# A change to a kernel

A Trainium2 kernel in raw Bass. Each change is traced through the code before it is run; then its result is given, and at the end why.

## The inputs

From the reference program:

~~~python
D_MODEL = 2048
BATCH = 1
SEQ = 256
DEPTH = 1
CHUNK = 64
Q_BLOCK = 128
N_BRANCH = 3
D_RNN = D_MODEL // 2
N_RNN_BLOCKS = 8
RNN_BLOCK = D_RNN // N_RNN_BLOCKS
CONV_WIDTH = 4
LRU_C = 8.0
N_HEADS = 8
HEAD_DIM = 128
D_ATTN = N_HEADS * HEAD_DIM
D_POOL = D_MODEL // 2
POOL_WINDOWS = (2, 4, 8, 16)
N_POOL_GROUPS = 4
POOL_GROUP = D_POOL // N_POOL_GROUPS
D_FF = ((-(-8 * D_MODEL // 3) + 255) // 256) * 256
NORM_EPS = 1e-6
IN_SIZES = (D_RNN, D_RNN, D_ATTN, D_ATTN, D_ATTN, N_HEADS, D_POOL, N_BRANCH * D_MODEL)
D_IN = D_RNN * 2 + D_ATTN * 3 + N_HEADS + D_POOL + N_BRANCH * D_MODEL
MIX_DIM = D_MODEL
RWKV_HEAD = 64
RWKV_DIM = MIX_DIM // 2
RWKV_HEADS = RWKV_DIM // RWKV_HEAD
RWKV_DECAY_LORA = max(32, int(round(1.8 * RWKV_DIM ** 0.5 / 32)) * 32)
RWKV_AAA_LORA = max(32, int(round(1.8 * RWKV_DIM ** 0.5 / 32)) * 32)
RWKV_MV_LORA = max(32, int(round(0.6 * RWKV_DIM ** 0.5 / 32)) * 32)
RWKV_GN_EPS = RWKV_HEAD * 1e-5
RWKV_L2_EPS = 1e-12
GDN_HEAD = 128
def setup_inputs(seed=0):
    out = dict(first_inputs(seed))
    for name, value in second_inputs(seed + 1).items():
        if name != "x":
            out[name + "_2"] = value
    return out
def setup_inputs(seed=0):
    import zlib
    import numpy as np
    out = dict(_drawn_inputs(seed))
    spreads = {}
    factors = {'b_rg': 37.67,
     'b_ig': 23.467,
     'rwkv_w_up_2': 8.0,
     'rwkv_a0_2': 3.591,
     'rwkv_k_k_2': 11.164,
     'rwkv_k_a_2': 2.701,
     'rwkv_r_k_2': 3.451,
     'rwkv_ln_w_2': 2.86,
     'rwkv_ln_b_2': 8.0,
     'gdn_norm_w_2': 3.067}
    for name, (base, spread) in spreads.items():
        noise = np.random.default_rng([zlib.crc32(name.encode()), seed]).standard_normal(out[name].shape)
        drawn = base * np.exp(spread * noise) if base else spread * noise
        out[name] = __import__('jax').numpy.asarray(drawn.astype(out[name].dtype))
    for name, factor in factors.items():
        out[name] = (out[name] * factor).astype(out[name].dtype)
    return out
~~~

## The kernel

This version passes the check below. Parts that the changes do not touch are left out, as marked.

~~~python
from contextlib import ExitStack
import concourse.bass as bass
from concourse import mybir
F32 = mybir.dt.float32
F32R = mybir.dt.float32r
ALU = mybir.AluOpType
ACT = mybir.ActivationFunctionType
AX_X = mybir.AxisListType.X
P = 128
T = 256
D = 2048
KT = D // P
NT = 8
# ... lines 14 to 23 left out
    def __init__(self, before, strips, bodies, sources, ends=None):
# ... lines 25 to 48 left out
def build(nc, a, out):
    ctx = ExitStack()
    with ctx:
        base = -(-nc.sbuf_base // 64) * 64
        RING, XO, HHO, HLO, HO = base, base + 48 * KB, base + 64 * KB, base + 80 * KB, base + 96 * KB
# ... lines 54 to 70 left out
        def bank(b):
            return psum[:, b, :]
# ... lines 73 to 107 left out
        ident = const("ident", [P, P])
        pair_at = const_at[0]
        ones = const("ones", [P, P])
# ... lines 111 to 180 left out
        def slot(name, off, shape=(NT, T)):
            return at(name, [P, *shape], off)
        R0, R1, R2, R3, R4, R5 = (RING + 8 * KB * n for n in range(6))
        w_upa = slot("w_up_a_up", TO + 16 * KB, (1024,))
        w_gu = slot("g_up", TO + 24 * KB, (2, 1024))
        lp = slot("lora", TO + 8 * KB, (3, T))
        lpd = slot("lora_shift", TO + 11 * KB, (3, T))
        spare = proj2[:, 40:48, :]
        Rw, Kw, Vw = proj2[:, 0:8, :], proj2[:, 8:16, :], proj2[:, 16:24, :]
        ld, reset = slot("log_decay", TO), spare
        cum, a_lr = slot("cum_decay", TO + 8 * KB), slot("a_rate", TO + 16 * KB)
        kk, rw_tmp, bonus = slot("kk", HO), slot("rw_scratch", HO + 8 * KB), slot("bonus", HHO + 8 * KB)
        gate_made = slot("rwkv_gate_made", TO + 24 * KB)
        AR = at("a_tilde_r", [P, 2, NT, T], HLO)
        at_f, Rt = AR[:, 0, :, :], AR[:, 1, :, :]
        bt_f = Rw
        gate2 = slot("rwkv_gate", R3)
        UNITS = (32, 64)
        at_tok, bt_tok = slot("a_tokens", R2, (2, 1024)), slot("b_tokens", R4, (2, 1024))
        kt_tok, v_tok2 = slot("k_tokens", HO, (2, 1024)), slot("v_tokens2", HHO, (2, 1024))
        gram = slot("rw_gram", TO, (4, *UNITS))
        nt_r, akt, rbt, rkt = (gram[:, k, :, :] for k in range(4))
        x_r = slot("rw_x", HO + 8 * KB, UNITS)
        GRAMS = [(cp, kind, g) for cp in range(2) for kind, g in (("b", 0), ("b", 1), ("x", 0), ("k", 0), ("k", 1))]
        GRAM_BANKS = (0, 2, 4, 6, 0, 2, 4, 6, 2, 6)
        xt_r, z_r = slot("rw_xt", R0, UNITS), slot("rw_z", R1, UNITS)
        z1, wt = slot("rw_z1", R5, UNITS), slot("rw_wt", WO + 8 * KB, (NT, T))
        u_tok, state = slot("rw_u", WO, (1024,)), slot("rwkv_state", WO + 4 * KB, (NT, 64))
        y_rw = Vw
        gn_sq = slot("gn_squares", R5)
        cv = proj2[:, 24:40, :]
        gn = [at(f"gdn_small{n}", [2 * H, T], HO + 8 * KB + KB * n) for n in range(8)]
        kk_rows, l2_rows = at("kk_rows", [64, T], ones_at), at("l2_rows", [64, T], ones_at)
        kk_rows_r, l2_rows_r = at("kk_rows_r", [64, T], row_sums_at, F32R), at("l2_rows_r", [64, T], row_sums_at, F32R)
        UP = slice(32, 64)
        l2s = slot("gdn_l2", TO + 16 * KB, (8, T))
        x_g, aqk = slot("gd_x", HLO, (16, P)), slot("gd_aqk_t", TO + 8 * KB, (16, P))
        nt_g, xt_g = slot("gd_nt", HO + 8 * KB, (16, P)), slot("gd_xt", TO + 16 * KB, (16, P))
        GU = (16, 64)
        x_gc, xt_gc = slot("gd_x_chunks", TO + 4 * KB, GU), slot("gd_xt_chunks", R2, GU)
        z_gc, z_low = slot("gd_z_chunks", TO, GU), slot("gd_z_lower", HLO + 8 * KB, GU)
        v_beta = slot("gd_v_beta", WO + 8 * KB, (16, P))
        k_bg, k_g = slot("gd_k_beta_g", HHO, (NT, P)), slot("gd_k_g", HHO + 4 * KB, (NT, P))
        q_g, s_g = slot("gd_q_g", TO + 24 * KB, (NT, P)), slot("gd_state", TO + 28 * KB, (NT, P))
        u_g = slot("gd_u", HLO, (16, P))
        w_g, v_new = slot("gd_w_t", HLO + 8 * KB, (NT, P)), slot("gd_v_new", HLO + 12 * KB, (NT, P))
        o_g, o_sq = slot("gd_o", HO + 8 * KB), slot("gd_o_sq", TO)
        z_sig = slot("gd_z_sig", R1)
        def hc(x):
            h = 2 * (x % 8) + x // 8
            return slice(64 * h, 64 * h + 64)
        def hr(x):
            return slice(64 * (x // 8), 64 * (x // 8) + 64)
        def bc(m, n):
            return m[:].unsqueeze(1).to_broadcast([P, n, P])
# ... lines 236 to 242 stand in the diff
                "gd_u1", "gd_u2", "gd_u3", "gd_w", "gd_s", "gd_ws", "gd_o0", "gd_o1", "gd_o2", "gd_o3", "gd_o_sum", "gd_o_bc0", "gd_o_bc1"],
            "scalar": ["lora_tok", "lora_act", "gd_beta", "gd_expA", "ld_out", "a_out", "g_out", "gd_eg_rows", "kk_sq", "gd_tok_exp",
# ... lines 245 to 251 stand in the diff
        made = {e: 0 for e in STEPS}
        def step(name):
            e, k = step_of[name]
            made[e] += 1
            assert made[e] == k, name
            return step_sem[e]
        def at_step(name):
            e, k = step_of[name]
            return step_sem[e], k
        sems = {}
        def S(name):
            if name not in sems:
                sems[name] = sem(name)
            return sems[name]
        landed = [sem(f"chunk_landed{s}") for s in range(4)]
        hi_ready, lo_ready = sem("chunk_hi_ready"), sem("chunk_lo_ready")
        chunks_used, strips_out = sem("chunks_used"), sem("strips_evacuated")
        par_landed = sem("params_landed")
        consts = sem("constants_built")
        x_piece = [sem(f"x_landed{q}") for q in range(4)]
        g_landed, g_turned, g_ready = sem("g_mix_landed"), sem("g_mix_transposed"), sem("g_mix_ready")
        par_turned, par_ready, x_ready = sem("params_transposed"), sem("params_ready"), sem("x_ready")
        n_turned, n_u, n_sq, n_hi, n_diag, n_sum, n_mean, n_root, h_ready = (
            sem(f"norm_{x}") for x in ("transposed", "gained", "squared", "hi", "rstd_diag", "rstd_rows", "mean", "root", "split"))
        first_half_used, scaled_act = sem("first_token_half_used"), sem("final_scaled_scalar")
        gain_landed, xg_ready, final_scaled = sem("gain_row_landed"), sem("x_gained"), sem("final_scaled")
        ffn_silu, ffn_up, ffn_turned, rows_read, col_ready = (
            sem(x) for x in ("ffn_silu", "ffn_up", "ffn_transposed", "rstd_rows_read", "rstd_col_ready"))
        y2_parts, y2_hi, y2_made = sem("y2_split"), sem("y2_hi"), sem("y2_made")
        merged_hi, y_hi = sem("merged_hi"), sem("y_hi")
        mw_landed, mix_tables = sem("mixer_weights_landed"), sem("mixer_tables_built")
        f_logits = sem("f_logits_summed")
        sp_abs, sp_exp = sem("softplus_abs"), sem("softplus_exp")
        pool_in, pool_mm = sem("pooled_ready"), sem("pool_product")
        conv_u, gates_mm, r_sig, i_sig = sem("conv_u"), sem("lru_gate_products"), sem("lru_r"), sem("lru_i")
        lru_a, lru_th, lru_sq, lru_var, lru_root = (sem(f"lru_{x}") for x in ("decay", "tanh", "decay_squared", "variance", "input_scale"))
        gelu_sq, gelu_arg, gelu_sig = sem("gelu_squared"), sem("gelu_argument"), sem("gelu_sigmoid")
        f_rows = sem("f_rows")
        sc_mm, sc_max, sc_exp, sc_p, sc_t, sc_pt, sc_o, sc_y = (
            sem(f"attn_{x}") for x in ("scores", "max", "exp", "probs", "transposed", "probs_t", "product", "out"))
        y_ready, merged_ready = sem("y_split"), sem("merged_split")
        merged_sum, merged_turned, ffn_hi = sem("merged_added"), sem("merged_transposed"), sem("ffn_hi")
        pool_out, lru_iu, lam_ready = sem("pool_out"), sem("lru_gated_input"), sem("lambda_ready")
        ffn_sig, ffn_split = sem("ffn_sigmoid"), sem("ffn_split")
        out_stored = sem("out_stored")
        chain = {k: sem(f"{k}_order") for k in ("vector", "scalar", "gpsimd", "tensor")}
        w_in = a["w_in"][0].rearrange("(k p) n -> p k n", p=P)
        def sl(w, k, c):
            return w[:, CK * k:CK * k + CK, bass.ds(c, CN)]
        def h_rhs(kt):
            return Hh[:, kt, :], Hl[:, kt, :]
        def mixed_rhs(n):
            return lambda kt: (Mh[:, kt, :], Ml[n][:, kt, :])
        SLOT = (5, 0, 1, 2, 3, 4)
        in1 = Gemm(None, [(4, h_rhs)] * 2, 6,
# ... lines 307 to 364 left out
        def _(sp):
# ... lines 366 to 370 left out
            sp.wait_ge(*at_step("rows_cleared"))
# ... lines 372 to 464 left out
        def _(gp):
            settle = settler(gp, "gpsimd")
            gp.memset(rows[1][:], 0.0).then_inc(step("rows_cleared"), 1)
            gp.memset(ident[:], 0.0)
            gp.memset(low_rows[:], 0.0)
            gp.memset(causal[:], 0.0)
            settle(gp.memset(ones[:], 1.0))
            gp.affine_select(out=ident[:], in_=ident[:], compare_op=ALU.not_equal, fill=1.0, base=0,
# ... lines 473 to 484 left out
                                        pattern=pattern, channel_multiplier=cm))
            settle(gp.affine_select(out=low_rows[:], in_=low_rows[:], compare_op=ALU.is_ge, fill=-1.0, base=47, pattern=[[0, 1]],
                                    channel_multiplier=-1))
            gp.affine_select(out=low_rows[0:32, :], in_=low_rows[0:32, :], compare_op=ALU.is_ge, fill=-1.0, base=15, pattern=[[0, 1]],
                             channel_multiplier=-1)
            sel_rows = sel[0:2 * H, :]
            settle(gp.memset(sel_rows, 1.0))
            keep(sel_rows, 0, [[1, 8 * P]], -64)
            gp.affine_select(out=sel_rows, in_=sel_rows, compare_op=ALU.is_ge, fill=0.0, base=63, pattern=[[-1, 8 * P]],
                             channel_multiplier=64).then_inc(mix_tables, 1)
            gp.wait_ge(ffn_split, FF // CN)
            for m in (head_ones, hsel):
                settle(gp.memset(m[:], 1.0))
            twice = lambda m: m[:].rearrange("p n (m r) -> p n m r", m=2)
            settle(gp.affine_select(out=twice(hsel), in_=twice(hsel), compare_op=ALU.is_ge, fill=0.0, base=0,
                                    pattern=[[P, NT], [0, 2], [-64, 2 * H]], channel_multiplier=1))
            settle(gp.affine_select(out=twice(hsel), in_=twice(hsel), compare_op=ALU.is_ge, fill=0.0, base=63,
                                    pattern=[[-P, NT], [0, 2], [64, 2 * H]], channel_multiplier=-1))
            keep(head_ones, 0, [[-CH, P // CH], [0, CH]], 1)
            keep(head_ones, CH - 1, [[CH, P // CH], [0, CH]], -1)
            def chunk_mask(m, first):
                n64 = [[0, CH]]
                for n in range(6):
                    s = 2 ** n
                    keep(m[:, n, :], -s - first, [[-s, CH // s], [0, s]], 1)
                    keep(m[:, n, :], 2 * s - 1 + first, [[2 * s, CH // (2 * s)], [0, 2 * s]], -1)
                keep(m[:, 6, :], -1 + first, [[1, CH]], -1)
                keep(m[:, 6, :], -first, [[-2, CH // 2], [0, 2]], 1)
                keep(m[:, 7, :], -1 + first, [[1, CH]], -1)
                keep(m[:, 8, :], first, [[1, CH]], -1)
                keep(m[:, 9, :], first, [[1, CH]], -1)
                keep(m[:, 9, :], -first, [[-1, CH]], 1)
                for n in range(10):
                    if first:
                        keep(m[:, n, :], -first, n64, 1)
                    else:
                        keep(m[:, n, :], CH - 1, n64, -1)
            settle(gp.memset(chunk_masks[:], 1.0))
            chunk_mask(chunk_masks, 0)
            gp.wait_ge(chunks_used, dn1.end)
            settle(gp.memset(chunk_masks_upper[:], 1.0))
            chunk_mask(chunk_masks_upper, CH)
            gp.tensor_tensor(chunk_masks[:], chunk_masks[:], chunk_masks_upper[:], ALU.add).then_inc(step("masks_built"), 1)
            gp.wait_ge(rows_read, 2)
            settle(gp.memset(hsel_pair[:], 1.0))
            settle(gp.affine_select(out=twice(hsel_pair), in_=twice(hsel_pair), compare_op=ALU.is_ge, fill=0.0, base=0,
                                    pattern=[[-2, NT], [0, 2], [1, 2 * H]], channel_multiplier=0))
            gp.affine_select(out=twice(hsel_pair), in_=twice(hsel_pair), compare_op=ALU.is_ge, fill=0.0, base=1,
                             pattern=[[2, NT], [0, 2], [-1, 2 * H]], channel_multiplier=0).then_inc(step("pair_built"), 1)
            gp.wait_ge(*at_step("r_shifted"))
            settle(gp.memset(reset, 1.0))
            gp.memset(reset.rearrange("p k (c t) -> p (k c) t", t=CH)[:, :, 0:1], 0.0).then_inc(step("reset_built"), 1)
            gp.wait_ge(*at_step("rk_sum"))
            centre = head_ones
            settle(gp.tensor_scalar(centre[:], centre[:], -1.0 / 64, None, ALU.mult))
# ... lines 540 to 545 stand in the diff
                last = gp.tensor_copy(x[:], bcc(chunk_eye, 32))
            last.then_inc(step("eyes_made"), 1)
            gp.wait_ge(S("rw_gram"), 20)
            gp.memset(state[:], 0.0).then_inc(S("rw_state"), 1)
            for half in range(2):
                hs = slice(4 * half, 4 * half + 4)
                for o, g, base, cm in ((0, x_g, -1, 1), (1, aqk, 0, -1)):
                    v = g[:].rearrange("p (c h) n -> p c h n", c=2)[:, :, hs, :]
                    gp.wait_ge(S("gd_gam"), 2 * half + o + 1)
                    gp.affine_select(out=v, in_=v, compare_op=ALU.is_ge, fill=0.0, base=base, pattern=[[0, 2], [0, 4], [-cm, P]],
                                     channel_multiplier=cm).then_inc(S("gd_gam_masked"), 1)
            gp.wait_ge(S("gd_gam_masked"), 4)
            gp.wait_ge(S("rw_y_mm"), 4)
            gp.memset(xt_g[64:P, :, 0:64], 0.0).then_inc(S("gd_xt_cleared"), 1)
            gp.wait_ge(S("gd_xt_cleared"), 1)
            for half in range(2):
                n = slice(4 * half, 4 * half + 4)
                gp.wait_ge(S("gn_m"), half + 1)
                if half:
                    gp.wait_ge(S("gn_b"), 1)
                gp.tensor_tensor(y_rw[:, n, :], y_rw[:, n, :], bonus[:, n, :], ALU.add).then_inc(S("gn_b"), 1)
        @block.tensor
        def _(pe):
            mm, tr = nc.tensor.matmul, nc.tensor.transpose
            def turn_x(q, s, x):
                for k in range(4):
                    for t in range(2):
                        last = tr(pair(s)[:, k, t * P:(t + 1) * P], x[:, t, (4 * q + k) * P:(4 * q + k + 1) * P], ident[:])
                last.then_inc(n_turned, 1)
            pe.wait_ge(consts, 2)
            pe.wait_ge(g_landed, 16)
            tr(bank(0)[:, 0:KT], g_rows[:], ident[0:KT, 0:KT]).then_inc(g_turned, 1)
            def first_turn(q):
                pe.wait_ge(x_piece[q], 16)
                wait(pe, n_u, q - 1)
                turn_x(q, 2 + q % 2, X)
            def turn_params():
                pe.wait_ge(n_u, 4)
                pe.wait_ge(par_landed, 16 * (sum(len(g) for g in groups) + 10))
# ... lines 585 to 592 stand in the diff
                    last = mm(bank(7)[:, t * P:(t + 1) * P], ones[:], rstd_diag[:, t, :], start=(t == 0), stop=True,
                              skip_group_check=True)
                last.then_inc(n_sum, 1)
            def product(g, i, j, acc, rhs, start, stop):
                pe.wait_ge(lo_ready, g.chunk(i, j) + 1)
                wh, wl = hi[j % g.hi], lo[j % g.ring]
                for f in range(4):
                    for k in range(CK):
                        xh, xl = rhs(k)
                        c = slice(f * P, (f + 1) * P)
                        mm(acc[:, f, :], wh[:, k, c], xh, start=(start and k == 0 and f % 2 == 0),
                           stop=False, skip_group_check=True)
                        mm(acc[:, f, :], wl[:, k, c], xh, start=False, stop=False, skip_group_check=True)
                        last = mm(acc[:, f, :], wh[:, k, c], xl, start=False,
                                  stop=(stop and k == CK - 1), skip_group_check=True)
                last.then_inc(chunks_used, 1)
            def product_tokens(g, i, j, acc, lhs, start, stop):
                pe.wait_ge(lo_ready, g.chunk(i, j) + 1)
                wh, wl = hi[j % g.hi], lo[j % g.ring]
                for t in range(2):
                    for k in range(CK):
                        xh, xl = lhs(k)
                        c = slice(t * P, (t + 1) * P)
                        mm(acc[:, t, :], xh[:, c], wh[:, k, :], start=(start and k == 0), stop=False, skip_group_check=True)
                        mm(acc[:, t, :], xh[:, c], wl[:, k, :], start=False, stop=False, skip_group_check=True)
                        last = mm(acc[:, t, :], xl[:, c], wh[:, k, :], start=False, stop=(stop and k == CK - 1),
                                  skip_group_check=True)
                last.then_inc(chunks_used, 1)
            def body(g, i, parts=None, n_norm=0, last_turn=None):
                j = 0
                for s, (n, rhs) in enumerate(g.strips):
                    wait(pe, strips_out, g.strip(i, s) - 1)
                    for c in range(n):
                        if parts is not None and s == 0:
                            pe.wait_ge(parts, 4 * n_norm + c + 1)
                        product(g, i, j, pair(s % 2), lambda k: rhs(CK * c + k), c == 0, c == n - 1)
                        if parts is not None and s == 0 and last_turn and c in last_turn:
                            last_turn[c]()
                        if parts is not None and s == 0 and c == n - 1:
                            rstd_rows(n_norm // 2)
                        j += 1
            def turn_merged(n):
                pe.wait_ge(merged_sum, 2 * n + 2)
                wait(pe, merged_ready, n - 1)
                for k in range(4):
                    for t in range(2):
                        last = tr(pair(2 + n % 2)[:, k, t * P:(t + 1) * P], gated[:, t, k * P:(k + 1) * P], ident[:])
                last.then_inc(merged_turned, 1)
            def merge_body(i):
                j = 0
                for s, (n, rhs) in enumerate(mer.strips):
                    pe.wait_ge(strips_out, mer.strip(i, s) - 1)
                    if i == 0 and s in (1, 5):
                        pe.wait_ge(y_ready, 2 if s == 1 else 3)
                    for c in range(n):
# ... lines 648 to 653 left out
            def turn_ffn(n_parts):
                pe.wait_ge(ffn_up, n_parts)
                for k in range(4):
                    for t in range(2):
                        last = tr(pair(2)[:, k, t * P:(t + 1) * P], act_up[:, t, k * P:(k + 1) * P], ident[:])
# ... lines 659 to 805 left out
            q, kk = proj[:, 2 * NT:3 * NT, :], proj[:, 3 * NT:4 * NT, :]
            def scores(h):
# ... lines 808 to 814 left out
                for t in range(2):
                    n, o = (t + 1) * P, t * P
                    dst = s[:, t * P:t * P + n]
                    mm(dst, q[:, h, o:o + P], kk[:, h, 0:n], start=(t == 0), stop=False, skip_group_check=True)
# ... lines 819 to 821 left out
            def turn(h):
                pe.wait_ge(sc_p, h + 1)
                wait(pe, sc_pt, h)
                for b in range(3):
                    last = tr(bank(6)[:, b * P:(b + 1) * P], probs[:, h % 2, b * P:(b + 1) * P], ident[:])
# ... lines 827 to 859 left out
            def lora_turn():
                pe.wait_ge(*at_step("lora_tok"))
                for t in range(2):
                    for o, c0, c1 in ((bank(6)[:, 0:T], 0, P), (bank(6)[:, T:2 * T], P, 2 * P), (bank(7)[0:32, 0:T], 2 * P, 288),
                                      (bank(7)[0:2 * H, T:2 * T], 288, 304), (bank(4)[0:2 * H, 0:T], 304, 320)):
                        last = tr(o[:, t * P:(t + 1) * P], lora_tok[:, t, c0:c1], ident[:])
# ... lines 866 to 898 left out
            def token_scalars():
# ... lines 900 to 902 left out
                once = ident[0:2 * H, 0:2 * H].rearrange("p (h r) -> p h r", r=2)[:, :, 0]
# ... lines 904 to 909 left out
            def in2_body(i):
                j = 0
                for s in range(2):
                    wait(pe, strips_out, in2.strip(i, s) - 1)
                    for c in range(4):
# ... lines 915 to 933 left out
                        if i == 3 and j == 0:
                            pe.wait_ge(*at_step("masks_built"))
# ... lines 936 to 945 left out
                        if i == 5 and j == 4:
                            pe.wait_ge(*at_step("rw_bonus"))
                            pe.wait_ge(*at_step("gd_sq"))
                            pe.wait_ge(*at_step("pair_built"))
# ... lines 950 to 953 left out
            pe.wait_ge(*at_step("l2_rows"))
            over_heads(4, l2_rows_r[UP, :]).then_inc(step("l2_bc"), 1)
            pe.wait_ge(strips_out, in2.sbase + in2.ns * in2.bodies)
            pe.wait_ge(*at_step("kw_made"))
            for cp in range(2):
                tk = slice(cp * P, (cp + 1) * P)
                for m, src in enumerate((ld, bt_f, Kw, Vw)):
                    if cp:
                        pe.wait_ge(S("rw_kv_tok_out" if m >= 2 else "rw_ab_tok_out"), m % 2 + 1)
                    elif m == 2:
                        pe.wait_ge(*at_step("gd_qk"))
                    if m == 3 and not cp:
                        pe.wait_ge(*at_step("centre_made"))
                    for n in range(NT):
                        o = bank(2 * m + n // 4)[:, (n % 4) * P:(n % 4 + 1) * P]
                        if m < 3:
                            last = tr(o, src[:, n, tk], ident[:])
# ... lines 971 to 973 left out
            pe.wait_ge(*at_step("rw_fm"))
# ... lines 975 to 1081 left out
            for g in range(4):
# ... lines 1083 to 1092 left out
                if g >= 2:
                    if g == 3:
                        pe.wait_ge(S("gd_nt_out"), 2)
                    for b in range(2):
                        for u in range(4):
                            last = tr(bank(6 + b)[:, u * P:(u + 1) * P], x_g[:, 8 * (g - 2) + 4 * b + u, :], ident[:])
                        last.then_inc(step(f"gd_nt{2 * (g - 2) + b}"), 1)
                wait(pe, S("rw_y_out"), 2 * (g - 1))
                for x in by_turns:
                    n = x % 8
                    last = mm(bank(c)[hr(x), n * 64:(n + 1) * 64], state[hr(x), n, :], Rt[hr(x), n, tc], start=(n == 0), stop=False,
# ... lines 1104 to 1135 left out
            def turn_v(m):
# ... lines 1137 to 1139 left out
                for u in range(4):
                    last = tr(bank(3 - m % 2)[:, u * P:(u + 1) * P], cv[:, 8 + 4 * (m % 2) + u, (m // 2) * P:(m // 2 + 1) * P], ident[:])
                last.then_inc(step(f"gd_v_t{m}"), 1)
            def turn_k(c):
                pe.wait_ge(S("gd_v_beta"), 3 + c)
                for u in range(4):
                    last = tr(bank(3 - c)[:, u * P:(u + 1) * P], cv[:, 4 + u, c * P:(c + 1) * P], ident[:])
# ... lines 1147 to 1260 left out
        def _(act):
# ... lines 1262 to 1276 left out
            def chunks(g, i, j0, j1):
                for j in range(j0, j1):
                    act.wait_ge(landed[j % g.ring], g.landed(i, j))
                    wait(act, chunks_used, g.chunk(i, j) - g.hi + 1)
                    A(hi[j % g.hi][:], raw[j % g.ring][:], ACT.Copy).then_inc(hi_ready, 1)
# ... lines 1282 to 1483 left out
            act.wait_ge(*at_step("lora_mm"))
            act.wait_ge(rows_read, 2)
            for t in range(2):
                A(lora_tok[:, t, 0:288], bank(4 + t)[:, 0:288], ACT.Copy, scale=rcol[:, t:t + 1])
                last = A(lora_tok[:, t, 288:320].rearrange("p (m r) -> p m r", r=2),
                         bank(4 + t)[:, 288:LC].unsqueeze(2).to_broadcast([P, 2 * H, 2]), ACT.Copy, scale=rcol[:, t:t + 1])
            last.then_inc(step("lora_tok"), 1)
            chunks(in2, 1, 4, 7)
            act.wait_ge(*at_step("lora_in"))
            A(lp[0:64, 0, :], lp[0:64, 0, :], ACT.Tanh)
            A(lp[:, 1, :], lp[:, 1, :], ACT.Sigmoid)
            A(lp[0:32, 2, :], lp[0:32, 2, :], ACT.Sigmoid).then_inc(step("lora_act"), 1)
            A(gb[:], gb[:], ACT.Sigmoid).then_inc(step("gd_beta"), 1)
            chunks(in2, 1, 7, 8)
            sp_e(2, gn[1][:])
            A(alog[:], alog[:], ACT.Exp).then_inc(step("gd_expA"), 1)
            def rate(dst, bias, got, done):
                act.wait_ge(*at_step(got))
                for n in range(NT):
                    last = A(dst[:, n, :], bank(4 + n // 2)[:, (n % 2) * T:(n % 2 + 1) * T], ACT.Sigmoid, bias=pcol(bias, n))
                last.then_inc(step(done), 1)
            chunks(in2, 2, 0, 2)
            rate(ld, "rwkv_w0_2", "zw_mm", "ld_out")
            chunks(in2, 2, 2, 4)
            rate(a_lr, "rwkv_a0_2", "za_mm", "a_out")
            chunks(in2, 2, 4, 6)
            act.wait_ge(*at_step("g_mm"))
            for b in range(4):
                last = A(gate_made[:, 2 * b:2 * b + 2, :].rearrange("p k n -> p (k n)"), bank(4 + b), ACT.Copy)
            last.then_inc(step("g_out"), 1)
            chunks(in2, 2, 6, 8)
            act.wait_ge(*at_step("gd_tok"))
            A(gb[:], row_sums[:], ACT.Exp).then_inc(step("gd_eg_rows"), 1)
            act.wait_ge(*at_step("kk"))
            A(rw_tmp[:], kk[:], ACT.Square).then_inc(step("kk_sq"), 1)
            chunks(in2, 3, 0, 1)
            act.wait_ge(*at_step("gd_tok_out"))
            A(tokp[:, 4:6, :], tokp[:, 0:2, :], ACT.Exp)
            A(tokp[:, 6, :], tokp[:, 6, :], ACT.Exp).then_inc(step("gd_tok_exp"), 1)
            act.wait_ge(*at_step("l_prev"))
            A(ld[:], ld[:], ACT.Exp).then_inc(step("e_prev"), 1)
            chunks(in2, 3, 1, 4)
            act.wait_ge(*at_step("kk_mean"))
            A(kk_rows[UP, :], kk_rows[UP, :], ACT.Sqrt).then_inc(step("kk_root"), 1)
            chunks(in2, 3, 4, 8)
            chunks(in2, 4, 0, 4)
            act.wait_ge(*at_step("at_made"))
            A(kk[:], cum[:], ACT.Exp).then_inc(step("e_plus"), 1)
            chunks(in2, 4, 4, 5)
            A(cum[:], cum[:], ACT.Exp, scale=-1.0).then_inc(step("e_minus"), 1)
            chunks(in2, 4, 5, 8)
            act.wait_ge(*at_step("gd_cv_qk"))
            A(cv[:, 0:8, :], spare, ACT.Sigmoid).then_inc(step("gd_sig_qk"), 1)
            chunks(in2, 5, 0, 4)
            act.wait_ge(*at_step("bt_made"))
            A(l2s[:], cv[:, 0:8, :], ACT.Square).then_inc(step("gd_sq"), 1)
# ... lines 1540 to 1548 stand in the diff
            for cp in range(2):
                for m, dst in enumerate((at_tok, bt_tok)):
                    act.wait_ge(S("rw_tok"), 4 * cp + m + 1)
                    A(dst[:, cp, :], psum[:, 2 * m:2 * m + 2, :].rearrange("p b n -> p (b n)"), ACT.Copy).then_inc(S("rw_ab_tok_out"), 1)
            act.wait_ge(S("rw_tok"), 8)
            A(v_tok2[:, 1, :], psum[:, 6:8, :].rearrange("p b n -> p (b n)"), ACT.Copy).then_inc(S("rw_ab_tok_out"), 1)
            for cp in range(2):
                act.wait_ge(S("rw_z1"), cp + 1)
                A(z1[:, 16 * cp:16 * cp + 16, :].rearrange("p u n -> p (u n)"), psum[:, 2:4, :].rearrange("p b n -> p (b n)"),
                  ACT.Copy).then_inc(S("rw_z1_out"), 1)
            for half in range(2):
                act.wait_ge(*at_step(f"gd_g_rows{half}"))
                hs = slice(4 * half, 4 * half + 4)
                for o, g in ((0, x_g), (1, aqk)):
                    for c in range(2):
                        for h in range(4 * half, 4 * half + 4):
                            rows_h = bank(2 + h % 4 // 2)[:, (h % 2) * T + c * P:(h % 2) * T + (c + 1) * P]
                            col_h = tokp[:, c, h:h + 1] if o else tokp[:, 8 + c, h:h + 1]
                            last = A(g[:, 8 * c + h, :], rows_h, ACT.Relu, bias=col_h, scale=-1.0 if o else 1.0)
                    last.then_inc(S("gd_fall"), 1)
                for o, g in ((0, x_g), (1, aqk)):
                    act.wait_ge(S("gd_fall"), 2 * half + o + 1)
                    v = g[:].rearrange("p (c h) n -> p c h n", c=2)[:, :, hs, :]
                    A(v, v, ACT.Exp, scale=-1.0).then_inc(S("gd_gam"), 1)
            act.wait_ge(S("inv_z_out"), 20)
            act.wait_ge(S("inv_x"), 20)
            for cp in range(2):
                act.wait_ge(S("rw_wt"), cp + 1)
                for g in (2 * cp, 2 * cp + 1):
                    last = A(wt[:, :, g * CH:(g + 1) * CH], bank(g).rearrange("p (n t) -> p n t", n=NT), ACT.Copy)
                last.then_inc(S("rw_wt_out"), 1)
            for g in range(4):
                cp, c = g // 2, g % 2
                tp = slice(64 * c, 64 * c + 64)
                act.wait_ge(S("rw_u_mm"), g + 1)
                A(u_tok[tp, 512:1024], bank(7 - 2 * cp)[tp, :], ACT.Copy).then_inc(S("rw_u_act"), 1)
                if g == 0:
                    A(z_sig[:], proj2[:, 40:48, :], ACT.Sigmoid).then_inc(S("gd_z_sig"), 1)
                if g >= 2:
                    for b in range(2):
                        act.wait_ge(*at_step(f"gd_nt{2 * (g - 2) + b}"))
                        u = 8 * (g - 2) + 4 * b
                        A(nt_g[:, u:u + 4, :].rearrange("p k n -> p (k n)"), bank(6 + b), ACT.Copy).then_inc(S("gd_nt_out"), 1)
                act.wait_ge(S("rw_y_mm"), g + 1)
                for f, y in ((ACT.Copy, y_rw), (ACT.Square, gn_sq)):
                    A(y[:, :, g * CH:(g + 1) * CH], bank(c).rearrange("p (k n) -> p k n", k=NT), f).then_inc(S("rw_y_out"), 1)
            def chunk_hi(n):
                chunks(wo2, 0, n, n + 1)
            def scaled_v(m):
                act.wait_ge(*at_step(f"gd_v_t{m}"))
                for u in range(4):
                    h, c = 4 * (m % 2) + u, m // 2
                    last = A(v_beta[:, 8 * c + h, :], bank(3 - m % 2)[:, u * P:(u + 1) * P], ACT.Copy, scale=tokp[:, 2 + c, h:h + 1])
                last.then_inc(S("gd_v_beta"), 1)
            def scaled_k(c):
                act.wait_ge(*at_step(f"gd_k_t{c}"))
# ... lines 1605 to 1608 left out
            act.wait_ge(*at_step("rw_fm"))
# ... lines 1610 to 1657 left out
        def _(dve):
# ... lines 1659 to 1687 left out
            def root_diagonals():
                for t in range(2):
                    last = V.tensor_scalar(rstd_diag[:, t, :], ident[:], rcol[:, t:t + 1], None, ALU.mult)
# ... lines 1691 to 1695 left out
            def chunks(g, i, j0, j1):
                for j in range(j0, j1):
                    dve.wait_ge(hi_ready, g.chunk(i, j) + 1)
                    r = j % g.ring
                    V.tensor_tensor(lo[r][:], raw[r][:], hi[j % g.hi][:].bitcast(F32), ALU.subtract).then_inc(lo_ready, 1)
# ... lines 1701 to 1742 left out
            def inverse_rows(rows, r):
                settle(V.reciprocal(rows[UP, :], rows[UP, :]))
                return split_rows(rows, r, UP)
# ... lines 1746 to 1876 left out
            V.tensor_copy(ident_r[:], ident[:])
# ... lines 1878 to 2126 left out
            for n in range(NT):
                last = V.tensor_scalar(kk[:, n, :], Kw[:, n, :], pcol("rwkv_k_k_2", n), None, ALU.mult)
            last.then_inc(step("kk"), 1)
# ... lines 2130 to 2154 left out
            dve.wait_ge(*at_step("reset_built"))
# ... lines 2156 to 2179 left out
            chunks(in2, 3, 4, 5)
            f(3, 0)
            dve.wait_ge(*at_step("kk_root"))
            inverse_rows(kk_rows, kk_rows_r).then_inc(step("kk_rows"), 1)
            chunks(in2, 3, 5, 6)
            settle(V.scalar_tensor_tensor(Kw, rw_tmp[:], 1.0, Kw, ALU.add, ALU.mult))
            chunks(in2, 3, 6, 7)
            for n in range(NT):
                last = V.scalar_tensor_tensor(rw_tmp[:, n, :], Rw[:, n, :], pcol("rwkv_r_k_2", n), Kw[:, n, :], ALU.mult, ALU.mult)
            last.then_inc(step("rk"), 1)
            chunks(in2, 3, 7, 8)
            dve.wait_ge(*at_step("kk_bc"))
            V.tensor_tensor(v4(kk[:]), psum[:, 4:8, :], v4(kk[:]), ALU.mult).then_inc(step("kk_out"), 1)
            chunks(in2, 4, 0, 1)
            f(3, 1)
            dve.wait_ge(*at_step("kk_out"))
            settle(V.tensor_tensor(a_lr[:], kk[:], a_lr[:], ALU.mult))
            chunks(in2, 4, 1, 2)
            dve.wait_ge(*at_step("e_prev"))
            V.scalar_tensor_tensor(ld[:], kk[:], -1.0, ld[:], ALU.mult, ALU.mult).then_inc(step("at_made"), 1)
            chunks(in2, 4, 2, 3)
            dve.wait_ge(*at_step("rk_sum"))
            V.tensor_tensor(v4(rw_tmp[:]), psum[:, 4:8, :], v4(Vw), ALU.mult).then_inc(step("rw_bonus"), 1)
            chunks(in2, 4, 3, 4)
            dve.wait_ge(strips_out, in2.strip(3, 1) + 1)
            settle(conv(0, 0))
            chunks(in2, 4, 4, 5)
            f(4, 0)
            settle(conv(0, 1))
            chunks(in2, 4, 5, 6)
            settle(conv(0, 2))
            chunks(in2, 4, 6, 7)
            conv(0, 3).then_inc(step("gd_cv_qk"), 1)
            chunks(in2, 4, 7, 8)
            dve.wait_ge(*at_step("e_plus"))
            settle(V.tensor_copy(chunk_decay[:], kk[:].rearrange("p k (c t) -> p k c t", t=CH)[:, :, :, CH - 1]))
            V.tensor_tensor(kk[:], Rw, kk[:], ALU.mult).then_inc(step("rt_made"), 1)
            chunks(in2, 5, 0, 1)
            f(4, 1)
            dve.wait_ge(*at_step("gd_sig_qk"))
            V.tensor_tensor(cv[:, 0:8, :], cv[:, 0:8, :], spare, ALU.mult).then_inc(step("gd_silu_qk"), 1)
            chunks(in2, 5, 1, 2)
            dve.wait_ge(*at_step("e_minus"))
            dve.wait_ge(*at_step("rt_made"))
            V.tensor_tensor(bt_f, a_lr[:], cum[:], ALU.mult).then_inc(step("bt_made"), 1)
            chunks(in2, 5, 2, 3)
            dve.wait_ge(*at_step("gd_silu_qk"))
            dve.wait_ge(strips_out, in2.strip(4, 1) + 1)
            settle(conv(1, 0))
            chunks(in2, 5, 3, 4)
            settle(conv(1, 1))
            chunks(in2, 5, 4, 5)
            settle(conv(1, 2))
            chunks(in2, 5, 5, 6)
            conv(1, 3).then_inc(step("gd_cv_v"), 1)
# ... lines 2235 to 2254 stand in the diff
                    V.tensor_copy(dst[:, cp, :], psum[:, 2 * m:2 * m + 2, :].rearrange("p b n -> p (b n)")).then_inc(S("rw_kv_tok_out"), 1)
            def under(x, mask, src, n):
                V_mask = mask.bitcast(mybir.dt.int32).unsqueeze(1).to_broadcast([P, n, CH // 2])
                return V.copy_predicated(x, V_mask, src)
            def gram_masks(i):
                cp, kind, g = GRAMS[i]
                dve.wait_ge(S("rw_gram"), 2 * i + 2)
                for half in range(2):
                    b = bank(GRAM_BANKS[i] + half)
                    if kind == "x":
                        u = slice(16 * cp + 8 * half, 16 * cp + 8 * half + 8)
                        under(x_r[:, u, 0::2], low_c[0][:, 0::2], b.rearrange("p (u n) -> p u n", u=8)[:, :, 0::2],
                              8).then_inc(S("rw_gram_out"), 1)
                        continue
                    u = slice(16 * cp + 8 * half + 4 * g, 16 * cp + 8 * half + 4 * g + 4)
                    both = b.rearrange("p (u m t) -> p u m t", u=4, m=2)
                    k = 0 if kind == "b" else 1
                    last = V.tensor_tensor(gram[:, k::2, u, :].rearrange("p m u t -> p u m t"), both,
                                           chunk_masks[:, 7:9, :].unsqueeze(1).to_broadcast([P, 4, 2, CH]), ALU.mult)
                    if kind == "b":
                        last = under(xt_r[:, u, 1::2], low0_t_c[:, 1::2], both[:, :, 0, 1::2], 4)
                    last.then_inc(S("rw_gram_out"), 1)
                if kind == "x":
                    dve.wait_ge(S("rw_gram_out"), 2 * i + 2)
                    for half in range(2):
                        dve.sem_inc(S("inv_x_out"), 1)
            def inverse_z(k, b):
                u = slice(8 * b, 8 * b + 8)
                dve.wait_ge(S("inv_z"), 4 * k + b + 1)
                V.tensor_tensor(z_r[:, u, :], bank(b % 2).rearrange("p (u n) -> p u n", u=8), bcc(low_c[k + 1], 8),
                                ALU.mult).then_inc(S("inv_z_out"), 1)
            def inverse_x(k, b):
                u = slice(8 * b, 8 * b + 8)
                dve.wait_ge(S("inv_x"), 4 * k + b + 1)
                m = (x_r if k < 4 else xt_r)[:, u, :]
                V.tensor_tensor(m, m, bank(4 + b).rearrange("p (u n) -> p u n", u=8), ALU.add).then_inc(S("inv_x_out"), 1)
            def inverse_turn(k, b):
                u = slice(8 * b, 8 * b + 8)
                dve.wait_ge(S("inv_x_out"), 4 * k + 4 + b + 1)
                V.transpose(xt_r[:, u, :], x_r[:, u, :]).then_inc(S("inv_xt_out"), 1)
            def gd_lower(c, h0, h1):
                if c == 0 and h0 == 0:
                    dve.wait_ge(*at_step("gd_gram"))
                    dve.wait_ge(S("gd_gam_masked"), 3)
                    dve.wait_ge(*at_step("gd_scalars"))
                for h in range(h0, h1):
                    last = V.scalar_tensor_tensor(x_g[:, 8 * c + h, :], bank(2 + c)[:, (h // 2) * P:(h // 2 + 1) * P],
                                                  tokp[:, 10 + c, h:h + 1], x_g[:, 8 * c + h, :], ALU.mult, ALU.mult)
                if h1 == H:
                    last.then_inc(S("gd_n"), 1)
            dve.wait_ge(*at_step("eyes_made"))
            for i in range(7):
                gram_masks(i)
            for k in range(5):
                inverse_z(k, 0)
# ... lines 2310 to 2394 left out
            for k in range(5):
# ... lines 2396 to 2403 left out
                elif k == 2:
                    dve.wait_ge(S("gn_root"), 1)
                    inverse_rows(head_rstd, head_rstd_r).then_inc(S("gn_rows"), 1)
# ... lines 2407 to 2450 left out
            inverse_rows(head_rstd, head_rstd_r).then_inc(S("gd_o_rows"), 1)
# ... lines 2452 to 2505 left out
~~~

## The check

Each version is built for the chip and then run in the instruction-level simulator with its race detector on. The run must end, and the outputs must be finite and agree with the reference within bounds. A version can fail by a data race, a semaphore race, a deadlock, NaN or inf, wrong values, a read of memory that it has not written, or a refusal by the build. The simulator fills memory that was never written with NaN and refuses most reads of bytes that still belong to an earlier tile.

## Change 1, to the kernel above

~~~diff
--- before.py
+++ after.py
@@ -236,7 +236,7 @@
         def bcc(m, n):
             return m.unsqueeze(1).to_broadcast([P, n, 64])
         STEPS = {
-            "gpsimd": ["rows_cleared", "masks_built", "pair_built", "reset_built", "centre_made", "eyes_made"],
+            "gpsimd": ["rows_cleared", "masks_built", "pair_built", "reset_built", "centre_made", "rw_fm", "eyes_made"],
             "tensor": ["lora_mm", "lora_turned", "zw_mm", "za_mm", "g_mm", "gd_tok", "kk_sum", "kk_bc", "rk_sum", "gd_l2", "l2_bc",
                 "gd_g_rows0", "gd_g_rows1", "gd_gram", "gd_nt0", "gd_nt1", "gd_nt2", "gd_nt3", "gd_qk_gram", "gn_var", "gd_v_t0", "gd_eg", "gd_v_t1", "gd_v_t2",
                 "gd_v_t3", "gd_k_t0", "gn_bc0", "gd_k_t1", "gn_bc1", "gd_z_low0", "gd_z_low1", "gd_x_low0", "gd_x_low1", "gd_u0",
@@ -245,7 +245,7 @@
                 "e_prev", "kk_root", "e_plus", "e_minus", "gd_sig_qk", "gd_sq", "gd_l2_root", "gd_sig_v", "gate_kept", "at_kept"],
             "vector": ["wf_spread", "f_raw", "rnn_out", "rows_rounded", "x_rescaled", "lora_lo", "ab_out", "lora_out", "lora_in", "kk", "r_shifted", "gd_cum",
                 "gd_tok_out", "l_prev", "gd_scalars", "kk_mean", "kk_rows", "rk", "kk_out", "at_made", "rw_bonus", "gd_cv_qk", "rt_made",
-                "gd_silu_qk", "bt_made", "gd_cv_v", "gd_l2_mean", "l2_rows", "kw_made", "gd_silu_v", "rw_fm", "gd_qk"],
+                "gd_silu_qk", "bt_made", "gd_cv_v", "gd_l2_mean", "kw_made", "gd_silu_v", "l2_rows", "gd_qk"],
         }
         step_sem = {e: sem(f"{e}_steps") for e in STEPS}
         step_of = {n: (e, k + 1) for e in STEPS for k, n in enumerate(STEPS[e])}
@@ -540,6 +540,8 @@
             gp.tensor_tensor(centre[:], centre[:], ident[:], ALU.add).then_inc(step("centre_made"), 1)
             gp.wait_ge(*at_step("rw_bonus"))
             gp.wait_ge(chunks_used, in2.end)
+            gp.wait_ge(*at_step("rt_made"))
+            gp.tensor_copy(Rt, kk[:]).then_inc(step("rw_fm"), 1)
             c0 = col["rwkv_ln_b_2"]
             settle(gp.tensor_tensor(bonus[:], rw_tmp[:], par1[:, c0:c0 + NT].unsqueeze(2).to_broadcast([P, NT, T]), ALU.add))
             for x in (x_r, xt_r):
@@ -585,8 +587,14 @@
                 for (c, k), tile in zip(spans, rows):
                     last = tr(bank(6)[:, c:c + k], tile[0:k, :], ident[0:k, 0:k])
                 last.then_inc(par_turned, 1)
+            def keep_clock(n):
+                for k in range(n):
+                    mm(bank(2)[:, 0:P], ident[:], ones[:], start=True, stop=True, skip_group_check=True)
+            keep_clock(5)
             first_turn(0)
+            keep_clock(5)
             first_turn(1)
+            keep_clock(5)
             def rstd_rows(n):
                 pe.wait_ge(n_diag, n + 1)
                 for t in range(2):
@@ -1540,9 +1548,9 @@
             chunks(in2, 5, 4, 7)
             act.wait_ge(*at_step("gd_l2_mean"))
             A(l2_rows[UP, :], l2_rows[UP, :], ACT.Sqrt).then_inc(step("gd_l2_root"), 1)
-            chunks(in2, 5, 7, 8)
             act.wait_ge(*at_step("gd_cv_v"))
             A(cv[:, 8:16, :], spare, ACT.Sigmoid).then_inc(step("gd_sig_v"), 1)
+            chunks(in2, 5, 7, 8)
             act.wait_ge(chunks_used, in2.end)
             A(gate2[:], gate_made[:], ACT.Copy).then_inc(step("gate_kept"), 1)
             A(at_f, ld[:], ACT.Copy).then_inc(step("at_kept"), 1)
@@ -2235,20 +2243,20 @@
             chunks(in2, 5, 6, 7)
             dve.wait_ge(*at_step("gd_l2"))
             V.tensor_scalar(l2_rows[UP, :], bank(4)[UP, 0:T], 1e-6, None, ALU.add).then_inc(step("gd_l2_mean"), 1)
-            chunks(in2, 5, 7, 8)
-            dve.wait_ge(*at_step("gd_l2_root"))
-            inverse_rows(l2_rows, l2_rows_r).then_inc(step("l2_rows"), 1)
             V.tensor_tensor(Kw, Kw, cum[:], ALU.mult).then_inc(step("kw_made"), 1)
             dve.wait_ge(*at_step("gd_sig_v"))
             V.tensor_tensor(cv[:, 8:16, :], cv[:, 8:16, :], spare, ALU.mult).then_inc(step("gd_silu_v"), 1)
             dve.wait_ge(*at_step("gd_silu_v"))
             f(5, 0)
+            chunks(in2, 5, 7, 8)
+            dve.wait_ge(*at_step("gd_l2_root"))
+            inverse_rows(l2_rows, l2_rows_r).then_inc(step("l2_rows"), 1)
             f(5, 1)
-            V.tensor_copy(Rt, kk[:]).then_inc(step("rw_fm"), 1)
             dve.wait_ge(*at_step("l2_bc"))
             V.scalar_tensor_tensor(v4(cv[:, 0:4, :]), v4(cv[:, 0:4, :]), float(P) ** -0.5, psum[:, 4:6, :], ALU.mult, ALU.mult)
             V.tensor_tensor(v4(cv[:, 4:8, :]), v4(cv[:, 4:8, :]), psum[:, 6:8, :], ALU.mult).then_inc(step("gd_qk"), 1)
             dve.wait_ge(*at_step("gate_kept"))
+            dve.wait_ge(*at_step("rw_fm"))
             for cp in range(2):
                 for m, dst in ((2, kt_tok), (3, v_tok2))[0:2 - cp]:
                     dve.wait_ge(S("rw_tok"), 4 * cp + m + 1)
~~~

### Trace

1. Hunks in order.
- STEPS: `rw_fm` moves from "vector" to "gpsimd", between `centre_made` and `eyes_made`. `l2_rows` moves behind `gd_silu_v`.
- Pool: waits for `rt_made`, then copies `kk` (HO) to `Rt` (HLO + 8 KB) and increments `rw_fm`.
- PE: three runs of `keep_clock(5)`, reading `ident` and `ones` and writing `bank(2)[:, 0:P]`.
- ACT: `chunks(in2, 5, 7, 8)` moves behind `gd_sig_v`.
- DVE: chunk 7 of body 5 and the `l2_rows` inversion move behind `f(5, 0)`. The `Rt` copy goes, and a wait for `rw_fm` is added before the `kt_tok` copies.

2. Step numbering. `step()` asserts `made[e] == k`.
- Pool code order: rows_cleared 1, masks_built 2, pair_built 3, reset_built 4, centre_made 5, rw_fm 6, eyes_made 7. This matches the list.
- DVE code order after `gd_cv_v`: gd_l2_mean, kw_made, gd_silu_v, l2_rows, gd_qk. The new list reads the same.
- ACT still has gd_l2_root, gd_sig_v, gate_kept, at_kept.
Every wait goes through `at_step`, so the numbers follow the lists and no assertion fires.

3. Pool copy, source side. Are the bytes of `kk` final? The last printed write is `V.tensor_tensor(kk[:], Rw, kk[:], ALU.mult).then_inc(step("rt_made"), 1)`. ACT's write of `kk` (`e_plus`) comes before it and DVE waits for that. Pool waits for `rt_made`, so the read after write is ordered across the engines.

4. Who overwrites `kk` afterwards? `kt_tok` is `slot(..., HO, (2, 1024))`, 8 KB, exactly the bytes of `kk`. Formerly DVE did both accesses; now Pool reads and DVE writes `kt_tok[:, 0, :]`. The added `dve.wait_ge(*at_step("rw_fm"))` stands before the `for cp` loop, so the write follows the completed read. `rw_tmp`, `x_r`, `gn` and `nt_g` begin at HO + 8 KB and do not touch `kk`, which ends there.

5. Pool copy, destination side. `Rt` covers HLO + 8 KB to HLO + 16 KB, where the low half of the normalised input lies, and PE reads that as a moving operand until the last in2 product. Could Pool write too early? `gp.wait_ge(chunks_used, in2.end)` stands before the copy, and `last.then_inc(chunks_used, 1)` sits on the last matmul of each product. The Trainium skill's TensorE page says matmuls complete in program order, so all the reads are done. ACT writes `at_f`, the other 8 KB, under the same wait.

6. Readers of `Rt`. PE has `pe.wait_ge(*at_step("rw_fm"))` before the gram products. The old DVE wait also implied that `f(5, 1)`, `l2_rows` and `gd_silu_v` were done. Is any of that lost? Before its transposes PE waits `strips_out` for `in2.sbase + in2.ns * in2.bodies`, which needs `f(5, 1)`, and on DVE that follows `gd_silu_v` and `l2_rows`. PE also waits for `gd_qk` itself at m == 2. ACT's later wait for `rw_fm` comes after `act.wait_ge(S("rw_y_mm"), g + 1)` up to 4, from PE work behind PE's own `rw_fm` wait. The implied order survives. `w_g` and `z_low`, which later reuse `Rt`, belong to that later work; their lines are partly left out and unchanged.

7. Operand legality. `Rt` and `kk` are both SBUF slots made with the default dtype, [P, 8, 256] on each side. Pool needs no PSUM access here. Each Q7 core reads its own 16 partitions, and the data came from DVE under a semaphore. The next Pool instruction, the `bonus` add, reads `rw_tmp` and `par1` and writes HHO + 8 KB, so it does not depend on the copy.

8. PE dummy matmuls. `pe.wait_ge(consts, 2)` comes first. Is `ones` written by then? `settle(gp.memset(ones[:], 1.0))` comes before the `affine_select` that makes `ident`. The `consts` increments are in left-out lines, but the existing transposes need `ident` under the same wait, and `ident` is finished after `ones`. Both constants are made alike by `const(name, [P, P])`. The output is 128 fp32 columns, 512 bytes in one bank.

9. Does bank 2 hold live data, or is it read at that time? `turn_x` uses `pair(2)` and `pair(3)`, and the bodies use `pair(s % 2)`. With two banks to a pair these are banks 4 to 7 and banks 0 to 3. `g_turned` is in bank 0. Bank 2 is first used by strip 1 of in1, whose first matmul has `start=(start and k == 0 and f % 2 == 0)`, true at f = 0. It clears the bits left by the dummies and overwrites. Nothing has been put there yet for another engine to read, so no bank conflict arises. Fifteen writes by one engine land in order. `pair_at`, where `ones` lies, is reused by `hsel_pair` only much later, behind many PE increments.

10. ACT and DVE around chunk 7, traced for a cycle.
- DVE: chunks 5 and 6, with `gd_cv_v` between them; wait `gd_l2`; `gd_l2_mean`; `kw_made`; wait `gd_sig_v`.
- ACT: chunks 4 to 6, wait `gd_l2_mean`, root, wait `gd_cv_v`, `gd_sig_v`, then chunk 7.
`gd_sig_v` needs only `gd_cv_v` and `gd_l2_mean`, both already past on DVE. `gd_l2` is a PE product tied to j == 4, before chunk 7; its exact lines are left out and unchanged. Then `f(5, 0)` needs strip 0, chunks 0 to 3, all split. ACT's chunk 7 releases DVE's chunk 7, PE finishes body 5, and `f(5, 1)` can run. No edge points back.

11. Does `f(5, 0)` before the chunk 7 split harm data? Body 5 lands in `proj2` 40:48, which is `spare`. The readers of `spare` are `gd_sig_v` on ACT and `gd_silu_v` on DVE, and `dve.wait_ge(*at_step("gd_silu_v"))` still stands in front of `f(5, 0)`. PE in strip 1 writes the other pair.

12. Earlier `kw_made`. It reads `cum`, and DVE has waited for `e_minus` before `bt_made`. `Kw` was last written long before, with a settle. PE transposes `Kw` only after waiting for `kw_made`. The later inversion still waits for `gd_l2_root`, and PE writes banks 4 to 7 for `l2_bc` only after `l2_rows`, which comes after DVE's read of bank 4 for `gd_l2_mean`.

13. Waits around the new cross-engine edge. DVE waits for `rw_fm`; Pool needs `rw_bonus`, `in2.end` and `rt_made`, and earlier `rk_sum`. PE reaches `in2.end` once DVE has split chunk 7, which precedes DVE's wait. PE's m == 3 wait for `centre_made` is met by Pool before the copy. No loop closes.

14. Weighing. No fault appeared. The riskiest new access is Pool's read of `kk` against DVE's write of `kt_tok` on the same bytes, closed by `dve.wait_ge(*at_step("rw_fm"))`. Next is the write of `Rt` over the low half, closed by `gp.wait_ge(chunks_used, in2.end)`. What remains open is only the body of `f` and the left-out waits. The forecast is a pass.

Verdict before the run: it passes the check (chance of passing: 88 in 100).

### Result

The version passed the check. It also gave the right result on a Trainium2 chip.

## Why change 1 passed

A near version failed with a data race:

~~~text
RaceCondition: Single-core race (core 0)
WRITE(k_tokens_171) without proper synchronization with prior op READ(kk_163) which is Pool instruction #120, but this WRITE is only synchronized with Pool instructions through #117.
Prior Instruction I-1161 :  PL TensorCopy wait:S[vector_steps]>=23 out=[dt.float32@a_tilde_r_167_set+2048:[[4096, 128], [1, 2048]]] in=[dt.float32@kk_163_set:[[2048, 128], [1, 2048]]]  update:S[gpsimd_steps]++1
Current Instruction I-17085 : DVE TensorCopy wait:S[rw_tok]>=3 out=[dt.float32@k_tokens_171_set:[[2048, 128], [1, 1024]]] in=[dt.float32@psum_set+2048:[[4096, 128], [1, 1024]]]  update:S[rw_kv_tok_out]++1
~~~

From that version to this one:

~~~diff
--- before.py
+++ after.py
@@ -2257,4 +2257,5 @@
             V.tensor_tensor(v4(cv[:, 4:8, :]), v4(cv[:, 4:8, :]), psum[:, 6:8, :], ALU.mult).then_inc(step("gd_qk"), 1)
             dve.wait_ge(*at_step("gate_kept"))
+            dve.wait_ge(*at_step("rw_fm"))
             for cp in range(2):
                 for m, dst in ((2, kt_tok), (3, v_tok2))[0:2 - cp]:
~~~

The riskiest place is the set of bytes at HO. `kk = slot("kk", HO)` and `kt_tok = slot("k_tokens", HO, (2, 1024))` each take 8 KB per partition there. Before the change, DVE copied `kk` to `Rt` and later wrote `kt_tok` itself. Now Pool reads `kk`, so DVE's write needs a semaphore that reports Pool's read as complete.

`dve.wait_ge(*at_step("rw_fm"))` before the `for cp` loop is that semaphore wait. The near version lacks only this line. Its message names the pair: the Pool TensorCopy I-1161, which reads `kk_163` after `S[vector_steps]>=23` (`rt_made`), and the DVE TensorCopy I-17085, which writes `k_tokens_171` after `S[rw_tok]>=3`. DVE was ordered only through Pool #117, while the read is #120. The wait for `rw_tok` cannot help, since the printed `pe.wait_ge(*at_step("rw_fm"))` stands after the transposes that fill the banks for `rw_tok`.

The copy's other sides are ordered too: `rt_made` covers the source, `gp.wait_ge(chunks_used, in2.end)` covers the old data under `Rt`, and PE waits for `rw_fm` before the gram products. The rule that an access on one engine must be ordered with another engine's conflicting access comes from the message, and the Trainium skill's architecture page calls unsynchronised access a hazard.

The trace in hindsight. The forecast was right. Step 4 decided it: it found that `kt_tok` covers exactly the bytes of `kk` and closed the pair with the added wait, the very pair in the near version's message. Step 5 (what lies under `HLO`), step 8 (where `consts` is incremented), step 9 (no earlier use of bank 2), step 10 (where `gd_l2` is issued) and step 11 (what `f` does) rested partly on left-out lines. The simulator pass settles these for the simulator: no race, no deadlock, right values. The chip run also gave the right result.

To carry over. When a copy moves to another engine, look for every later write to its source bytes under any other slot name, and check that the writing engine waits, directly or through a chain, for the moved copy's completion.
